# A change to a kernel

A Trainium2 kernel in raw Bass. Each change is traced through the code before it is run; then its result is given, and at the end why.

## The inputs

From the reference program:

~~~python
D_MODEL = 2048
BATCH = 1
SEQ = 256
DEPTH = 2
N_A_LAYERS = DEPTH // 2
N_B_LAYERS = DEPTH - N_A_LAYERS
SSM_WIDTH = D_MODEL // 2
SSM_GROUP = 16
SSM_GROUPS = SSM_WIDTH // SSM_GROUP
SSM_STATE = 64
DT_MIN = 0.001
DT_MAX = 0.1
N_HEADS = 16
HEAD_DIM = 128
N_KV_HEADS = 4
HEADS_PER_KV = N_HEADS // N_KV_HEADS
ATTN_WIDTH = N_HEADS * HEAD_DIM
KV_WIDTH = N_KV_HEADS * HEAD_DIM
N_BRANCH = 3
CMP_BLOCK = 32
CMP_STRIDE = 16
SEL_BLOCK = 64
N_SELECT = 16
WINDOW = 512
Q_BLOCK = 64
B_IN_WIDTH = ATTN_WIDTH * (1 + N_BRANCH) + N_BRANCH * N_HEADS
LN_EPS = 1e-5
DEEPNORM_ALPHA = (2 * DEPTH) ** 0.25
DEEPNORM_BETA = (8 * DEPTH) ** -0.25
MASK_VALUE = -1e30
FORCE_SCORE = 1e6
DEPTH_2 = 1
EPS = 1e-6
CHUNK = 64
A_HEADS = 8
A_DK = 128
A_DV = 128
A_WIDTH = A_HEADS * A_DV
B_QK_HEADS = 4
B_V_HEADS = 8
B_DK = 128
B_DV = 128
B_WIDTH = B_V_HEADS * B_DV
CONV = 4
B_CONV_CH = 2 * B_QK_HEADS * B_DK + B_WIDTH
MIX_WIDTH = A_WIDTH + B_WIDTH
P_HEADS = 8
N_KEYS = 128
P_DKEY = 256
def setup_inputs(seed=0):
    out = dict(first_inputs(seed))
    for name, value in second_inputs(seed + 1).items():
        if name != "x":
            out[name + "_2"] = value
    return out
def setup_inputs(seed=0):
    import zlib
    import numpy as np
    out = dict(_drawn_inputs(seed))
    spreads = {}
    factors = {'a_lam_re': 64.0,
     'a_lam_im': 29.016,
     'a_log_dt': 31.488,
     'a_b_re': 34.808,
     'a_b_im': 36.864,
     'a_c_re': 34.184,
     'a_c_im': 34.304,
     'a_b_glu': 61.037,
     'cmp_pos_k': 64.0,
     'cmp_pos_v': 8.0,
     'hgrn_norm_g_2': 57.886,
     'gdn_norm_g_2': 58.392,
     'final_norm_g_2': 24.596,
     'ffn_norm_g_2': 19.873}
    for name, (base, spread) in spreads.items():
        noise = np.random.default_rng([zlib.crc32(name.encode()), seed]).standard_normal(out[name].shape)
        drawn = base * np.exp(spread * noise) if base else spread * noise
        out[name] = jnp.asarray(drawn.astype(out[name].dtype))
    for name, factor in factors.items():
        out[name] = (out[name] * factor).astype(out[name].dtype)
    return out
~~~

## The kernel

This version passes the check below. Parts that the changes do not touch are left out, as marked.

~~~python
import itertools
from contextlib import ExitStack
import numpy as np
import concourse.bass as bass
from concourse import mybir
F32 = mybir.dt.float32
F32R = mybir.dt.float32r
BF16 = mybir.dt.bfloat16
U32 = mybir.dt.uint32
ALU = mybir.AluOpType
ACT = mybir.ActivationFunctionType
AX = mybir.AxisListType
# ... lines 13 to 18 left out
PIECE = 1024
RAW = 3
SLOTS = 6
BANKS = 3
BANK = 512
# ... lines 24 to 61 left out
LOW0 = RING0 + RAW * PIECE
WORK0 = LOW0 + SLOTS * PIECE // 2
X_HIGH = SLOTS * PIECE
# ... lines 65 to 76 left out
class Steps:
    def __init__(self, eng, own):
        self.eng, self.own, self.n = eng, own, {}
    def __call__(self, ins, sem=None):
# ... lines 81 to 84 left out
        self.eng.wait_ge(sem, self.n[key])
class Kernel:
    def __init__(self, nc, ctx, ins, out):
        self.nc, self.ctx, self.ins, self.out, self.part = nc, ctx, ins, out, []
        self.mem = ctx.enter_context(nc.sbuf_tensor("mem", [P, MEM], F32))
        self.rounded = ctx.enter_context(nc.sbuf_tensor("rounded", [P, ROUNDED], F32R))
        self.ps = ctx.enter_context(nc.psum_tensor("ps", [P, 8, BANK], F32))
        self.landed = [self.sem(f"piece_landed_{s}") for s in range(RAW)]
        self.high_done = self.sem("high_done")
        self.low_done = self.sem("low_done")
        self.multiplied = self.sem("multiplied")
# ... lines 96 to 102 left out
        self.part = []
# ... lines 104 to 110 left out
        self.part = []
        for s in self.steps.values():
            s.n = {id(s.own): s.n.get(id(s.own), 0)}
    def at(self, off, n):
        assert WORK0 + off + n <= MEM, (off, n)
        return self.mem[:, WORK0 + off:WORK0 + off + n]
    def split_x(self, low, at=0, n=KC * T):
        return self.rounded[:, X_HIGH + at:X_HIGH + at + n], self.at(low, n // 2).bitcast(BF16)
    def split_small(self, low, n, at=0):
        return self.rounded[:, SMALL_HIGH + at:SMALL_HIGH + at + n], self.at(low, n // 2).bitcast(BF16)
    def raw(self, s):
        return self.mem[:, RING0 + s * PIECE:RING0 + (s + 1) * PIECE]
    def parts(self, s):
        low = LOW0 + s * PIECE // 2
        return self.rounded[:, s * PIECE:(s + 1) * PIECE], self.mem[:, low:low + PIECE // 2].bitcast(BF16)
    def stepper(self, eng, own):
        key = id(own)
        if key not in self.steps:
            self.steps[key] = Steps(eng, own)
        self.steps[key].eng = eng
        return self.steps[key]
    def stream(self, sp, upto, ahead=RAW):
        upto = min(PIECES * upto + ahead, PIECES * AT_EXPERTS + RAW)
        while self.issued < upto:
# ... lines 135 to 139 left out
            groups = (end - i) // RAW
            if i >= RAW and groups >= 2:
                with sp.Fori(0, groups) as g:
                    for j in range(RAW):
                        sp.wait_ge(self.low_done, g * RAW + (i + j - RAW + 1))
                        sp.dma_start(self.raw((i + j) % RAW),
                                     src[bass.ds(g * RAW + (i + j + shift), 1)].rearrange("a p n -> (a p) n")
                                     ).then_inc(self.landed[(i + j) % RAW], 16)
                self.issued += groups * RAW
            else:
                if i >= RAW:
                    sp.wait_ge(self.low_done, i - RAW + 1)
                sp.dma_start(self.raw(i % RAW), src[i + shift]).then_inc(self.landed[i % RAW], 16)
                self.issued += 1
    def high(self, act, c, m=0, per=0):
        act.wait_ge(self.landed[c % RAW], (m * (per // RAW) + (c // RAW + 1)) * 16)
        if c >= SLOTS:
            act.wait_ge(self.multiplied, m * per + (c - SLOTS + 1))
        self.nc.scalar.copy(self.parts(c % SLOTS)[0], self.raw(c % RAW)).then_inc(self.high_done, 1)
    def low(self, dve, c, m=0, per=0):
        wh, wl = self.parts(c % SLOTS)
        dve.wait_ge(self.high_done, m * per + (c + 1))
        self.nc.vector.tensor_tensor(wl, self.raw(c % RAW), wh.bitcast(F32), ALU.subtract).then_inc(self.low_done, 1)
    def tiles(self, eng, n, body, loop=True):
        groups = n // BANKS if loop else 0
        done = 0
        if groups >= 2:
            with eng.Fori(0, groups) as g:
# ... lines 168 to 172 left out
    def piece_products(self, c, part, bank, act, kind):
        products = channel_products if kind == "channel" else token_products
        for n, (i, half, kk) in enumerate(KINDS[part % 2]):
# ... lines 176 to 182 left out
            a, b = products(self.parts(c % SLOTS), act, ws, xs)[i]
# ... lines 184 to 187 left out
    def piece(self, pe, c, act, kind):
        t, part = divmod(c, PIECES)
# ... lines 190 to 192 left out
        self.piece_products(c, part, t % BANKS, act, kind).then_inc(self.multiplied, 1)
    def multiply(self, pe, first, n, act, kind, ready=None):
        def body(t, j, g):
            bank = (first + j) % BANKS
            pe.wait_ge(self.bank_free, g * BANKS + (first + j + 1))
            for part in range(PIECES):
# ... lines 199 to 202 left out
                self.piece_products(c, part, bank, act, kind).then_inc(self.multiplied, 1)
        self.tiles(pe, n, body)
    def split_and_drain(self, eng, first, n, split, emit=None):
        def pieces(c, g):
            for part in range(PIECES):
                split(eng, PIECES * (first + c) + part, g, PIECES * BANKS)
        def drain(t, j, g):
            if emit:
                eng.wait_ge(self.multiplied, g * PIECES * BANKS + PIECES * (first + j + 1))
# ... lines 212 to 216 left out
        self.tiles(eng, n - 1, body, first > 0)
# ... lines 218 to 253 left out
class Residual:
# ... lines 255 to 258 left out
    def pieces(self, j):
        at = PIECES * (self.first + j)
        return range(at + (0 if j else RAW), at + PIECES)
# ... lines 262 to 264 left out
        for i, (to, name, layer) in enumerate(self.loads):
# ... lines 266 to 275 left out
    def first_high(self, act):
        for c in range(RAW):
            self.k.high(act, PIECES * self.first + c)
    def first_low(self, dve):
        for c in range(RAW):
# ... lines 281 to 300 left out
    def low(self, dve):
# ... lines 302 to 305 left out
        for j in range(n + 1):
# ... lines 307 to 309 left out
            if j:
                t = self.first + j - 1
                dve.wait_ge(k.multiplied, PIECES * (t + 1))
# ... lines 313 to 331 left out
def s5_mixer(k):
# ... lines 333 to 350 left out
    dense = [k.at(S5_M0 + 1024 * i, 1024) for i in range(2)]
    dense_at = [b_dense] + [dense[n % 2] for n in range(1, 7)] + [b_dense]
# ... lines 353 to 358 left out
    xs, z_done, g_high, g_low, sig_done, y_done, y_high, y_low = (k.sem(n) for n in (
        "x_rows z_silu g_high g_low sigmoids y_gated y_high y_low").split())
    rows_in, stats = k.sem("ln_rows"), k.at(LN_ST, 48)
    G0, A0, N_GA = PIECES * AT_GLU, PIECES * AT_A_OUT, PIECES * (N_GLU + N_A_OUT)
    half = lambda a, h: a[:, 1024 * h:1024 * h + 1024]
# ... lines 364 to 387 left out
    with nc.Block() as block:
        @block.sync
        def _(sp):
            for n in range(PIECES):
                sp.dma_start(x_raw[:, n * 1024:(n + 1) * 1024],
                             ins["x_t"][:, n * 1024:(n + 1) * 1024]).then_inc(x_in[n], 16)
                if n < RAW:
                    sp.dma_start(k.raw(n), ins["weights"][n]).then_inc(k.landed[n], 16)
                    k.issued += 1
            k.stream(sp, AT_GLU, ahead=2 * RAW)
# ... lines 398 to 401 left out
        def _(act):
# ... lines 403 to 438 left out
            make_dense(dense[1], b2, b_in_dense)
            a(nc.scalar.mul(ct[0][:, 1024:], ct[0][:, 1024:], -1.0), negated)
            def turned_out(l):
                for n in range(4):
                    act.wait_ge(turned, 4 * l + n + 1)
                    nc.scalar.copy(bt[l][:, n * BANK:(n + 1) * BANK], ps[:, 4 + n, :]).then_inc(b_copied, 1)
# ... lines 445 to 451 left out
            for t in range(N_A_IN):
# ... lines 453 to 457 left out
                act.wait_ge(k.multiplied, PIECES * (t + 1))
                dst, src = uz[:, t * BANK:(t + 1) * BANK], ps[:, t % BANKS, :]
# ... lines 460 to 507 left out
            for n in range(N_GLU):
                more(4 if n == 0 else 2)
                t = AT_GLU + n
                act.wait_ge(k.multiplied, PIECES * (t + 1))
# ... lines 512 to 523 left out
        def _(pe):
            def turn(l):
# ... lines 526 to 529 left out
                for n in range(4):
                    if l:
                        pe.wait_ge(b_copied, 4 * (l - 1) + n + 1)
                    for j in range(4):
                        at = n * BANK + j * P
# ... lines 535 to 567 left out
            def outputs(h, sp):
# ... lines 569 to 571 left out
                for jj in range(4):
                    j = 4 * h + jj
                    for l in range(STEP):
                        for c in range(2):
                            for s in (2 * sp, 2 * sp + 1):
                                i = 4 * j + s
                                at = c * BANK + ((s % 2) * 4 + jj) * NG
# ... lines 579 to 584 left out
            def gated_pieces(first, n, parts, low, glu):
                for t in range(first, first + n):
                    pe.wait_ge(k.bank_free, t + 1)
                    for part in range(PIECES):
# ... lines 589 to 591 left out
                        for i, kk, sub in itertools.product(range(3), range(ECH // PIECES), range(4 if glu else 2)):
                            c = part * (ECH // PIECES) + kk
                            if glu:
                                out = ps[:, t % BANKS + 3 * (sub // 2), (sub % 2) * T:(sub % 2) * T + T]
                                a, b = channel_products(k.parts(piece % SLOTS), parts,
                                                        slice(kk * 512 + sub * P, kk * 512 + sub * P + P),
                                                        slice(c * T, (c + 1) * T))[i]
                            else:
                                out = ps[:, t % BANKS + 3 * sub, :]
                                a, b = token_products(k.parts(piece % SLOTS), parts, slice(kk * 512, (kk + 1) * 512),
# ... lines 602 to 605 left out
                        mm.then_inc(k.multiplied, 1)
# ... lines 607 to 623 left out
            gated_pieces(AT_GLU, N_GLU, gel_parts, g_low, True)
# ... lines 625 to 630 left out
        def _(dve):
# ... lines 632 to 702 left out
            turn_by(0, dense[1], "cr", "ci")
# ... lines 704 to 789 left out
            for h in range(2):
                dve.wait_ge(g_high, h + 1)
                tt(half(gel_parts[1], h), half(gel, h), half(gel_parts[0], h).bitcast(F32), ALU.subtract).then_inc(g_low, 1)
# ... lines 793 to 805 left out
            for n in range(N_A_OUT):
# ... lines 807 to 809 left out
                dve.wait_ge(k.multiplied, PIECES * (t + 1))
# ... lines 811 to 843 left out
def attention(k):
# ... lines 845 to 884 left out
    def keys(tile, g, n):
        return kv[:, tile * BANK + g * T:tile * BANK + g * T + n]
    def values(tile, g, kb):
        at = (tile + g // 2) * BANK + kb * 256 + (g % 2) * HD
# ... lines 889 to 894 left out
    with nc.Block() as block:
# ... lines 896 to 1025 left out
        def _(act):
            a = k.stepper(act, k.astep)
            at = [0]
            def drain(s):
                act.wait_ge(k.multiplied, first + PIECES * (s + 1))
                if s < N_KV + 8:
                    to = (KV + s * BANK) if s < N_KV else QT + (s - N_KV) * BANK
                else:
                    m, b = divmod(s - N_KV - 8, 3)
                    to = Z + (8 * b + m) * BANK
                nc.scalar.copy(k.at(to, BANK), ps[:, (AT_KV + s) % BANKS, :]).then_inc(k.bank_free, 1)
# ... lines 1037 to 1053 left out
            def copy(i):
                tt, h = STEPS[i]
                act.wait_ge(turned, i + 1)
                if i >= 2:
                    act.wait_ge(o_ready, i - 1)
                n = 2 * (tt + 1) * P
                nc.scalar.copy(probT[i % 2][:, 0:n], ps[:, 5, 0:n]).then_inc(pt_ready, 1)
# ... lines 1061 to 1070 left out
            def silu(m, b0, b1):
                act.wait_ge(k.bank_free, drained(N_KV + 8 + 3 * m + b1 - 1))
                zs = z.rearrange("p (b w) -> p b w", b=3)[:, b0:b1, m * BANK:(m + 1) * BANK]
# ... lines 1074 to 1077 left out
            upto(RAW - HIGH_AHEAD)
# ... lines 1079 to 1117 left out
            def y_high(j):
                act.wait_ge(full, j + 1)
                act.wait_ge(k.multiplied, first + n_pieces - 3 + j // 2)
                nc.scalar.copy(mh[:, j * BANK:(j + 1) * BANK], ps[:, Y_BANKS[j], :]).then_inc(split, 1)
# ... lines 1122 to 1130 left out
        def _(dve):
# ... lines 1132 to 1138 left out
            def raise_source(i):
                dve.wait_ge(small_in, 64)
                dve.wait_ge(k.bank_free, drained(2 * i + 1))
                tiles = kv[:, 2 * i * BANK:(2 * i + 2) * BANK].rearrange("p (h t) -> p h t", t=T)
# ... lines 1143 to 1176 left out
            def copy(i):
                tt, h = STEPS[i]
                s = st[i % 2]
                if i >= 2:
                    dve.wait_ge(o_read, i - 1)
                dve.wait_ge(e_ready, i + 1)
                v(nc.vector.reciprocal(s[:, 6:8], s[:, 4:6]))
                v(tt_(s[:, 8:10], s[:, 6:8], gate[:, tt * 48 + 16 + h:tt * 48 + 48:16], ALU.mult))
                dve.wait_ge(c_turned, i + 1)
                v(nc.vector.tensor_copy(cT[i % 2][0:NCMP, :], ps[0:NCMP, 6 + i % 2, 384:512]), ct_ready)
# ... lines 1187 to 1205 left out
            for n in range(PIECES):
                upto(min(n + 1, RAW) - LOW_AHEAD)
# ... lines 1208 to 1246 left out
            def y_low(j):
                dve.wait_ge(split, j + 1)
                tt_(ml[:, j * BANK:(j + 1) * BANK], ps[:, Y_BANKS[j], :], mh[:, j * BANK:(j + 1) * BANK].bitcast(F32),
# ... lines 1250 to 1283 left out
def second_mixers(k):
# ... lines 1285 to 1307 left out
    half = lambda a, f: a[:, f * 1024:(f + 1) * 1024]
# ... lines 1309 to 1351 left out
    with nc.Block() as block:
# ... lines 1353 to 1560 left out
        def _(act):
            a = k.stepper(act, k.astep)
            at = [0]
            def drain(s):
                act.wait_ge(k.multiplied, first + PIECES * (s + 1))
# ... lines 1566 to 1587 left out
            def turn_out(n):
                b, tt = divmod(n, 2)
                act.wait_ge(turned, n + 1)
                nc.scalar.copy(tok[:, tt * D + b * BANK:tt * D + (b + 1) * BANK],
# ... lines 1592 to 1600 left out
            upto(RAW - HIGH_AHEAD)
# ... lines 1602 to 1644 left out
            for n in range(4):
                act.wait_ge(qk_turned, n + 1)
                nc.scalar.copy(qkt[:, n * BANK:(n + 1) * BANK], ps[:, 4 + n, :]).then_inc(qk_copied, 1)
# ... lines 1648 to 1705 left out
            for n in range(4):
                act.wait_ge(kturned, n + 1)
                nc.scalar.copy(ktok[:, n * BANK:(n + 1) * BANK], ps[:, 4 + n, :]).then_inc(kt_ready, 1)
            upto(AT_CHUNKS + 1)
            roots(1)
            for tt in range(TT):
                upto(AT_CHUNKS + CHUNK_GAP * (NCH * (tt + 1) - 1) + 1)
                act.wait_ge(ho_ready, NCH * (tt + 1))
                for n in range(2):
                    a(nc.scalar.copy(mix[:, tt * D + n * BANK:tt * D + (n + 1) * BANK], ps[:, 6 + n, :]), ho_copied)
# ... lines 1716 to 1721 left out
            def mix_high(i):
                b = MIX_TURN[i]
                act.wait_ge(full, i + 1)
                act.wait_ge(k.multiplied, first + n_pieces - 3 + b // 2)
                nc.scalar.copy(mh[:, b * BANK:(b + 1) * BANK], ps[:, MIX_BANKS[i], :]).then_inc(split, 1)
# ... lines 1727 to 1750 left out
        def _(dve):
# ... lines 1752 to 1792 left out
            for n in range(PIECES):
                upto(min(n + 1, RAW) - LOW_AHEAD)
# ... lines 1795 to 2000 left out
                new = st[(cc + 1) % 2]
                d3 = ps[:, 4:6, :].rearrange("p b n -> p (b n)").rearrange("p (h d) -> p h d", h=AH)
                n3 = new.rearrange("p (h d) -> p h d", h=AH)
                f = fac.rearrange("p (h n) -> p h n", h=AH)[:, :, cc:cc + 1].to_broadcast([P, AH, P])
                dve.wait_ge(ds_ready, cc + 1)
                if cc == 0:
                    v(tt_(n3, d3, f, ALU.mult), hs_ready)
                else:
                    if cc >= 2:
                        dve.wait_ge(ho_ready, cc)
                    v(tt_(n3, st[cc % 2].rearrange("p (h d) -> p h d", h=AH), d3, ALU.add))
                    v(tt_(n3, n3, f, ALU.mult), hs_ready)
                if cc == 0:
                    dve.wait_ge(squared, 16)
                    means(1)
                if cc == 3:
                    dve.wait_ge(gains_in, 16)
                    dve.wait_ge(root, 1)
                    one_over(1)
            for tt in range(TT):
                rooted(1, tt)
                upto(AT_CHUNKS + CHUNK_GAP * HG_CH + tt)
            dve.wait_ge(squared, 32)
            means(0)
            dve.wait_ge(k.bank_free, drained(23))
            gate(1, 0)
            upto(AT_CHUNKS + CHUNK_GAP * HG_CH + 2)
            gate(1, 1)
            upto(AT_CHUNKS + CHUNK_GAP * HG_CH + 3)
            dve.wait_ge(root, 2)
            one_over(0)
            for tt in range(TT):
                rooted(0, tt)
                upto(AT_CHUNKS + CHUNK_GAP * HG_CH + 4 + tt)
            upto(n_pieces)
            def gates_of(n):
                dve.wait_ge(k.bank_free, drained(24 + n))
                for tt in range(TT):
                    gate(0, tt, 256 * n, 256)
            def mix_low(i):
                b = MIX_TURN[i]
                dve.wait_ge(split, i + 1)
                tt_(ml[:, b * BANK:(b + 1) * BANK], ps[:, MIX_BANKS[i], :],
                    mh[:, b * BANK:(b + 1) * BANK].bitcast(F32), ALU.subtract).then_inc(low, 1)
            for n in range(3):
                gates_of(n)
            tail.first_low(dve)
            for i in range(3):
                mix_low(i)
            gates_of(3)
            for i in range(3, 8):
                mix_low(i)
            tail.low(dve)
def token_head(k, base, tt, h):
    return k.at(base + (h // 2) * BANK + tt * 256 + (h % 2) * P, P)
WG, HN_LOW, YACC = 0, 32768, H3
QRY, SUBK, SC, CAND = 8192, 12288, 14336, 18432
TOPS = 22528
LOWEST = -3.0e38
LEAD, HELD = 16, 5
STORED = LEAD - HELD
HELD_BANK = (2, 3, 4, 5, 0)
PER_GROUP = 4
GATE_GROUPS = T // PER_GROUP
E1T, E2T, GT = (YACC + T * i for i in range(3))
GROWS, GCOLS, GDIST = YACC + 768, YACC + 2304, YACC + 3840
GATE_BANK = (6, 7, 1)
CANDS = 80
SECTIONS = ((0, 0, 2, 16), (32, 2, 2, 8), (48, 4, 4, 4), (64, 8, 8, 2))
def sixteen(k, v, values, out, index):
    vector = k.nc.vector
    v(vector.max(out[:, 0:8], values))
    v(vector.max_index(index[:, 0:8], out[:, 0:8], values))
    v(vector.match_replace(values, out[:, 0:8], values, LOWEST))
    v(vector.max(out[:, 8:16], values))
    v(vector.max_index(index[:, 8:16], out[:, 8:16], values))
def peer(k):
    nc, ps = k.nc, k.ps
    hT = k.split_x(HN_LOW)
    h3, hn, f_st = k.at(H3, 4096), k.at(0, 4096), k.at(FFN_ST, 64)
    k.h3_rows = nc.dram_tensor("h3_rows", (P, TT * D), F32, kind="Internal").ap()
    k.spilled, f_mean, f_root, normed, h_full, h_high, h_low = (k.sem("fn_" + n) for n in (
        "rows_spilled means roots rows turned high low").split())
    final, f_rows = k.at(0, 4096), k.at(4096, 2048)
    fin_in, fin_squared, fin_mean, fin_root, fin_recip, fin_scaled, out_first, out_second, out_stored = (
# ... lines 2086 to 2091 stand in the diff
    at = lambda i, n=512: k.at(TOPS + 512 * i, n)
    top, top_i, top_f = at(0), at(1).bitcast(U32), at(2)
    best, pos, half_u, e1, e2, gate, pf = (at(3 + i, 256) for i in range(7))
    pos, half_u = pos.bitcast(U32), half_u.bitcast(U32)
    s16 = at(10, 16)
    steps16 = k.at(TOPS + 512 * 10 + 256, 256)
    big = k.at(TOPS + 512 * 11, 4096)
    w, w_t = k.at(WG, 32768), k.at(WG, 32768).rearrange("p (i t) -> p t i", t=T)
    y = k.at(YACC, 4096)
    e1t, e2t, gt = (k.at(o, T) for o in (E1T, E2T, GT))
    rows = [k.at(GROWS + 512 * b, 512) for b in range(3)]
    cols = [k.at(GCOLS + 512 * b, 512) for b in range(3)]
    gparts = [k.split_small(P + 256 * i - WORK0, 512, 512 * i) for i in range(2)]
    keys_in, copied, sums, raised, e_done, chosen, turned, e_out = (k.sem("pq_" + n) for n in (
        "keys copied sums raised exps chosen turned turned_out").split())
    dist = [k.at(GDIST + P * b, P) for b in range(2)]
    rows_ready, last_row, cols_ready, product, placed, merged = (k.sem("gm_" + n) for n in (
        "rows_ready last_row_ready cols_ready product placed merged").split())
    stored, gelu_done, gated, g_high, g_low, y_full, y_free, reloaded = (k.sem("ex_" + n) for n in (
# ... lines 2111 to 2117 stand in the diff
    LAST_BANK = (3, 1, 2, 0, 4, 5, 6, 7)
    LAST_WAIT = (PAIRS - 2, PAIRS - 2, PAIRS - 1, PAIRS) + tuple(8 * WITH_UP - 3 + i for i in range(4))
    def u_piece(j, part):
        return E0 + PIECES * (j if j < LEAD else 2 * j - LEAD) + part
    def v_piece(j, part):
        return E0 + PIECES * (LEAD + (2 * j + 1 if j < WITH_UP else WITH_UP + j)) + part
    def u_tile(j):
        return max(2 * j - 1, 0)
    def v_tile(j):
        return min(2 * j + 2, 2 * PAIRS - 1)
    def slot_of(j):
        return w[:, j * 512:(j + 1) * 512]
# ... lines 2130 to 2140 stand in the diff
    with nc.Block() as block:
        @block.sync
        def _(sp):
            def load(c, tile, part, m=0, looped=False):
                sp.wait_ge(k.low_done, m * PER + (c - RAW + 1))
                at_ = PIECES * tile + part
                src = (k.ins["experts"][bass.ds(m * PER + at_, 1)].rearrange("a p n -> (a p) n") if looped
                       else k.ins["experts"][at_])
                sp.dma_start(k.raw(c % RAW), src).then_inc(k.landed[c % RAW], 16)
            def step(j, m, looped):
                if j == WITH_UP + 4:
                    sp.dma_start(f_rows, k.ins["final_norm_g_2"]).then_inc(fin_in, 16)
                if j < WITH_UP:
                    for part in range(PIECES):
                        load(u_piece(j + LEAD, part), u_tile(j + LEAD), part, m, looped)
                for part in range(PIECES):
                    load(v_piece(j, part), v_tile(j), part, m, looped)
            sp.dma_start(k.h3_rows, h3).then_inc(k.spilled, 16)
            sp.dma_start(subk, k.ins["sub_keys"]).then_inc(keys_in, 16)
            k.stream(sp, AT_EXPERTS, ahead=0)
            for j in range(LEAD):
                for part in range(PIECES):
                    load(u_piece(j, part), u_tile(j), part)
            run(sp, step)
            sp.wait_ge(out_first, 2)
            sp.dma_start(k.out[:, 0:D], final[:, 0:D]).then_inc(out_stored, 16)
            sp.wait_ge(out_first, 3)
            sp.wait_ge(out_second, 1)
            sp.dma_start(k.out[:, D:2 * D], final[:, D:2 * D]).then_inc(out_stored, 16)
            sp.wait_ge(out_stored, 16 * TT)
        @block.tensor
        def _(pe):
            def scores(h):
                pe.wait_ge(k.bank_free, AT_WQ + h + 1 + BANKS)
                if h >= 5:
                    pe.wait_ge(copied, h - 4)
                for tt in range(TT):
                    for c in (2 * h, 2 * h + 1):
                        to = tt * 256 + (c % 2) * P
                        mm = nc.tensor.matmul(ps[:, 3 + h % 5, to:to + P], qry[:, c * T + tt * P:c * T + tt * P + P],
                                              subk[:, c * P:(c + 1) * P], start=True, stop=True)
                mm.then_inc(sums, 1)
            def up_piece(c, part, bank, m=0, looped=False):
                pe.wait_ge(k.low_done, m * PER + (c + 1))
                for n, (i, half, kk) in enumerate(KINDS[part % 2]):
                    kc = part * (KC // PIECES) + kk
                    a, b = channel_products(k.parts(c % SLOTS), hT,
                                            slice(kk * 256 + half * P, kk * 256 + half * P + P),
                                            slice(kc * T, (kc + 1) * T))[i]
                    if looped and i == 1:
                        b = packed[:, kc * T:(kc + 1) * T]
                    mm = nc.tensor.matmul(ps[:, bank, half * T:half * T + T], a, b,
                                          start=(part == 0 and n == 0),
                                          stop=(part == PIECES - 1 and n == len(KINDS[0]) - 1), skip_group_check=True)
                mm.then_inc(k.multiplied, 1)
            def up(j, m, looped):
                if j == LEAD and not looped:
                    pe.wait_ge(placed, GATE_GROUPS - 1)
                elif j >= LEAD:
                    pe.wait_ge(gated, m * BODY + (j - 2))
                elif j >= 3:
                    pe.wait_ge(stored, j - 2)
                for part in range(PIECES):
                    up_piece(u_piece(j, part), part, j % 3, m, looped)
            def held_piece(n):
                i, part = divmod(n, PIECES)
                if part == 0:
                    if HELD_BANK[i] < 3:
                        pe.wait_ge(stored, STORED)
                    else:
                        pe.wait_ge(e_out, 3)
                up_piece(u_piece(STORED + i, part), part, HELD_BANK[i])
            def turn(i):
                pe.wait_ge(chosen, i + 1)
                if i == 0:
                    pe.wait_ge(copied, PH)
                for tt in range(TT):
                    mm = nc.tensor.transpose(ps[:, 3 + i, tt * P:(tt + 1) * P], (e1, e2, gate)[i][:, tt * P:(tt + 1) * P],
                                             k.ident)
                mm.then_inc(turned, 1)
            def gates(n):
                b = n % 3
                pe.wait_ge(rows_ready, n + 1)
                pe.wait_ge(last_row, n + 1)
                pe.wait_ge(cols_ready, n + 1)
                if n == 2:
                    pe.wait_ge(stored, STORED)
                if n >= 3:
                    pe.wait_ge(placed, n - 2)
                for j in range(PER_GROUP):
                    mm = nc.tensor.matmul(ps[:, GATE_BANK[b], j * P:(j + 1) * P], rows[b][:, j * P:(j + 1) * P],
                                          cols[b][:, j * P:(j + 1) * P], start=True, stop=True)
                mm.then_inc(product, 1)
            def down(j, m, looped):
                pe.wait_ge(g_low, m * BODY + (j + 1))
                if j == 0 and not looped:
                    pe.wait_ge(gated, LEAD)
                    pe.wait_ge(placed, GATE_GROUPS)
                for part in range(PIECES):
                    c = v_piece(j, part)
                    pe.wait_ge(k.low_done, m * PER + (c + 1))
                    for tt in range(TT):
                        n = 8 * j + 2 * part + tt
                        if j == WITH_UP:
                            pe.wait_ge(gated if 2 * part + tt < 4 else y_free,
                                       LAST_WAIT[2 * part + tt])
                        elif j < WITH_UP and (looped or n >= 4):
                            pe.wait_ge(y_free, m * 8 * BODY + (n - 3))
                        bank = 4 + n % 4 if j < WITH_UP else LAST_BANK[2 * part + tt]
                        for i, half in itertools.product((0, 1, 2) if tt == 0 else (2, 1, 0), range(2)):
# ... lines 2251 to 2256 stand in the diff
                                                        i == 2 - 2 * tt),
                                                  skip_group_check=True)
                        mm.then_inc(k.multiplied if tt else y_full, 1)
            def step(j, m, looped):
                if j < WITH_UP:
                    up(j + LEAD, m, looped)
                down(j, m, looped)
                if j == BODY - 1 and not looped:
                    pe.wait_ge(pack_done, PIECES)
            k.turn_rows(pe, hn, normed, h_full, AT_WQ)
            pe.wait_ge(keys_in, 16)
            for h in range(PH):
                if h == 0:
                    for part in range(PIECES):
                        pe.wait_ge(h_low, TT * (part + 1))
                        k.piece(pe, PIECES * AT_WQ + part, hT, "channel")
                else:
                    k.multiply(pe, AT_WQ + h, 1, hT, "channel")
                if h:
                    scores(h - 1)
            up(0, 0, False)
            scores(PH - 1)
            for j in range(1, STORED):
                up(j, 0, False)
            for i in range(3):
                turn(i)
            piece = 0
            for n in range(GATE_GROUPS):
                if early_slot(n):
                    held_piece(piece)
                    piece += 1
                gates(n)
            run(pe, step)
        @block.scalar
        def _(act):
            a = k.stepper(act, k.astep)
            early = iter(range(E0, E0 + PIECES * (LEAD + 1)))
            def high(n):
                for _, c in zip(range(n), early):
                    k.high(act, c)
            def copy(h):
                act.wait_ge(sums, h + 1)
                nc.scalar.copy(sc.rearrange("p (t n) -> p t n", t=TT)[:, :, h * 256:(h + 1) * 256],
                               ps[:, 3 + h % 5, :].rearrange("p (t n) -> p t n", t=TT)).then_inc(copied, 1)
            def gelu(c, bank, m=0):
                act.wait_ge(k.multiplied, m * PER + (c + 1))
                nc.scalar.activation(ps[:, bank, :], ps[:, bank, :], ACT.Gelu).then_inc(gelu_done, 1)
            def held_gelu(i):
                gelu(u_piece(STORED + i, PIECES - 1), HELD_BANK[i])
            def row(n):
                b, t = n % 3, n * PER_GROUP + PER_GROUP - 1
                if n == 0:
                    act.wait_ge(e_out, 3)
                if n >= 3:
                    act.wait_ge(product, n - 2)
                a(nc.scalar.activation(dist[n % 2], k.iota, ACT.Abs, bias=e1t[:, t:t + 1], scale=-1.0))
                nc.scalar.activation(rows[b][:, PER_GROUP * P - P:], dist[n % 2], ACT.Relu, bias=gt[:, t:t + 1],
                                     scale=-2.0).then_inc(last_row, 1)
            def place(n):
                act.wait_ge(merged, n + 1)
# ... lines 2317 to 2322 stand in the diff
                act.wait_ge(gated, m * BODY + (j + 1))
                if looped or j >= 2:
                    act.wait_ge(k.multiplied, m * PER + (v_piece(j - 2, PIECES - 1) + 1))
# ... lines 2326 to 2334 stand in the diff
                    for part in range(PIECES):
                        cols = slice(part * PIECE, (part + 1) * PIECE)
                        nc.scalar.copy(packed[:, cols], tops(hT[0], cols.start, cols.stop)).then_inc(pack_done, 1)
            act.wait_ge(f_mean, 1)
            nc.scalar.activation(f_st[:, 20:22], f_st[:, 18:20], ACT.Sqrt).then_inc(f_root, 1)
            for c in range(PIECES * AT_WQ, PIECES * AT_WQ + RAW):
                k.high(act, c)
            k.copy_turned(act, hT, h_full, h_high, AT_WQ)
            k.high(act, PIECES * AT_WQ + RAW)
            for h in range(PH):
                if h + 1 < PH:
                    for c in range(PIECES * (AT_WQ + h + 1), PIECES * (AT_WQ + h + 2)):
                        k.high(act, c)
                else:
                    high(PIECES)
                act.wait_ge(k.multiplied, PIECES * (AT_WQ + h + 1))
                nc.scalar.copy(qry[:, h * BANK:(h + 1) * BANK], ps[:, (AT_WQ + h) % BANKS, :]).then_inc(k.bank_free, 1)
                if h:
                    copy(h - 1)
            for j in range(STORED):
                high(PIECES)
                act.wait_ge(k.multiplied, u_piece(j, PIECES - 1) + 1)
                nc.scalar.activation(slot_of(j), ps[:, j % 3, :], ACT.Gelu).then_inc(stored, 1)
                if j == 0:
                    copy(PH - 1)
                if j == 6:
                    act.wait_ge(raised, 1)
                    nc.scalar.activation(gate, gate, ACT.Exp).then_inc(e_done, 1)
            piece = 0
            high(1)
            row(0)
            row(1)
            for n in range(GATE_GROUPS):
                if n + 2 < GATE_GROUPS:
                    row(n + 2)
                if early_slot(n):
                    high(1)
                    if piece and piece % PIECES == 0:
                        held_gelu(piece // PIECES - 1)
                    piece += 1
                place(n)
            held_gelu(HELD - 1)
            act.wait_ge(k.spilled, 16)
            act.dma_start(y, k.h3_rows).then_inc(reloaded, 16)
            run(act, step)
            nc.scalar.activation(fin[:, 24:26], fin[:, 16:18], ACT.Sqrt)
            for n in range(2 * PIECES):
                part, tt = divmod(n, TT)
                act.wait_ge(y_free, 8 * WITH_UP + n + 1)
                to = tt * D + part * BANK
                a(nc.scalar.activation(k.at(FIN_SQ, BANK),
                                       y[:, to:to + BANK], ACT.Square,
                                       accum_out=fin[:, 4 * tt + part:4 * tt + part + 1]), fin_squared)
            act.wait_ge(fin_mean, 1)
            nc.scalar.activation(fin[:, 12:14], fin[:, 10:12], ACT.Sqrt).then_inc(fin_root, 1)
            act.wait_ge(fin_recip, 1)
            act.wait_ge(fin_scaled, 2 * (PIECES - 1))
            nc.scalar.mul(final[:, D:D + 3 * BANK], final[:, D:D + 3 * BANK], fin[:, 15:16]).then_inc(out_second, 1)
        @block.vector
        def _(dve):
            v = k.stepper(dve, k.vstep)
            tt_, ts_ = nc.vector.tensor_tensor, nc.vector.tensor_scalar
            early = iter(range(E0, E0 + PIECES * (LEAD + 1)))
            def low(n):
                for _, c in zip(range(n), early):
                    k.low(dve, c)
            def best_row(h, n):
                r = (n // 2) * 16 + 2 * h + n % 2
                sixteen(k, v, sc[:, r * P:(r + 1) * P], top[:, r * 16:(r + 1) * 16], top_i[:, r * 16:(r + 1) * 16])
            def best_keys(h):
                dve.wait_ge(copied, h + 1)
                for n in range(4):
                    best_row(h, n)
                    low(1)
            for at_, i0, ni, nj in SECTIONS:
                v(ts_(starts[:, i0:i0 + ni], k.iota[:, 0:ni], float(nj), float(at_), ALU.mult, ALU.add))
            v(nc.vector.memset(limit, 31))
            v(nc.vector.tensor_reduce(f_st[:, 16:18], f_st[:, 0:16].rearrange("p (t n) -> p t n", t=TT), AX.X, ALU.add))
            v(ts_(f_st[:, 18:20], f_st[:, 16:18], 1.0 / D, EPS, ALU.mult, ALU.add), f_mean)
            dve.wait_ge(f_root, 1)
# ... lines 2415 to 2417 left out
            for n in range(PIECES):
                if n < RAW:
# ... lines 2420 to 2422 left out
            for h in range(PH):
                for n in range(PIECES):
                    if h or n >= RAW:
# ... lines 2426 to 2439 left out
            t4 = top.rearrange("p (n a j) -> p n a j", a=2, j=TOPK)
# ... lines 2441 to 2514 left out
            def collect(j, m, looped, part):
                for tt in range(TT):
                    n = 8 * min(j, WITH_UP) + 2 * part + tt
                    bank = 4 + n % 4 if j < WITH_UP else LAST_BANK[2 * part + tt]
                    if tt:
                        dve.wait_ge(k.multiplied, m * PER + (v_piece(j, part) + 1))
                    else:
                        dve.wait_ge(y_full, m * PIECES * BODY + (PIECES * j + part + 1))
                    if looped or n:
                        dve.wait_ge(y_free, m * 8 * BODY + n)
                    a = tt * D + part * BANK
                    nc.vector.tensor_tensor(y[:, a:a + BANK], y[:, a:a + BANK], ps[:, bank, :],
                                            ALU.add).then_inc(y_free, 1)
                    if j == PAIRS - 1 and part < PIECES - 1:
                        if part == 0 and tt == 0:
                            dve.wait_ge(fin_in, 16)
                        dve.wait_ge(y_free, 8 * WITH_UP + 2 * part + tt + 1)
                        v(tt_(final[:, a:a + BANK], y[:, a:a + BANK], f_rows[:, part * BANK:(part + 1) * BANK], ALU.mult),
                          fin_scaled)
            def step(j, m, looped):
                if looped or 1 <= j <= WITH_UP:
                    gates_of = w[:, bass.ds(m * (512 * BODY) + (j + LEAD - 1) * 512, 512)]
                    dve.wait_ge(gelu_done, m * BODY + (j + HELD))
                    tt_(gates_of, ps[:, (j + LEAD - 1) % 3, :], gates_of, ALU.mult).then_inc(gated, 1)
                high, low_ = gparts[j % 2]
                dve.wait_ge(g_high, m * BODY + (j + 1))
                tt_(low_, w[:, bass.ds(m * (512 * BODY) + j * 512, 512)], high.bitcast(F32),
                    ALU.subtract).then_inc(g_low, 1)
                if j < WITH_UP:
                    for part in range(PIECES):
                        k.low(dve, v_piece(j, part), m, PER)
                for part in range(PIECES):
                    if j < PAIRS - 1:
                        for u in {0: (0, 1), 1: (2,), 2: (3,), 3: ()}[part]:
                            k.low(dve, v_piece(j, PIECES) + u, m, PER)
                    if j == 0 and part == 0 and not looped:
                        dve.wait_ge(reloaded, 16)
                    if j < WITH_UP or j == PAIRS - 1:
                        collect(j, m, looped, part)
            run(dve, step)
            dve.wait_ge(y_free, 8 * (WITH_UP + 1))
# ... lines 2556 to 2560 left out
            def last_part(tt):
                at = slice(tt * D + 3 * BANK, (tt + 1) * D)
                nc.vector.scalar_tensor_tensor(out=final[:, at], in0=y[:, at], scalar=fin[:, 14 + tt:15 + tt],
                                               in1=f_rows[:, 3 * BANK:], op0=ALU.mult, op1=ALU.mult).then_inc(out_first, 1)
            ts_(final[:, 0:3 * BANK], final[:, 0:3 * BANK], fin[:, 14:15], None, ALU.mult).then_inc(out_first, 1)
# ... lines 2566 to 2573 left out
def host_arrays(v):
    f = np.float32
    v = {name: np.asarray(a) for name, a in v.items()}
    def tiles(w, width):
        kk, n = w.shape
        w = w.reshape(PIECES, kk // P // PIECES, P, n // width, width).transpose(3, 0, 2, 1, 4)
        return w.reshape(PIECES * (n // width), P, PIECE)
# ... lines 2581 to 2604 left out
    u = u.reshape(PAIRS, PIECES, P, PIECE)
    vt = v["peer_v_2"][0].reshape(P, PAIRS, 2, PIECES, D // PIECES).transpose(1, 3, 0, 2, 4)
    vt = vt.reshape(PAIRS, PIECES, P, PIECE)
    experts = np.empty((2 * PAIRS, PIECES, P, PIECE), f)
# ... lines 2609 to 2615 left out
    arrays = {
        "x_t": rows(np.ascontiguousarray(x.T)), "x_rows": rows(x),
        "weights": np.concatenate(weights), "experts": experts.reshape(2 * PAIRS * PIECES, P, PIECE),
# ... lines 2619 to 2657 left out
~~~

## The check

Each version is built for the chip and then run in the instruction-level simulator with its race detector on. The run must end, and the outputs must be finite and agree with the reference within bounds. A version can fail by a data race, a semaphore race, a deadlock, NaN or inf, wrong values, a read of memory that it has not written, or a refusal by the build. The simulator fills memory that was never written with NaN and refuses most reads of bytes that still belong to an earlier tile.

## Change 1, to the kernel above

~~~diff
--- before.py
+++ after.py
@@ -2086,6 +2086,7 @@
         k.sem("fin_" + n) for n in "rows squares means roots reciprocals scaled first second stored".split())
     fin = k.at(6144, 64)
     packed, pack_done = k.at(WG, 2048).bitcast(BF16), k.sem("ex_packed")
+    v_tops = [k.at(WG + 2048 + PIECE // 2 * part, PIECE // 2).bitcast(BF16) for part in range(SLOTS)]
     qry, subk, sc = k.at(QRY, 4096), k.at(SUBK, 2048), k.at(SC, 4096)
     cand, starts = k.at(CAND, 16 * CANDS), k.at(CAND + 16 * CANDS, 16)
     limit = k.at(CAND + 16 * CANDS + 16, 1).bitcast(U32)
@@ -2111,7 +2112,7 @@
         "stored gelu_done gated g_high g_low y_full y_free rows_reloaded").split())
     E0 = PIECES * AT_EXPERTS
     WITH_UP = PAIRS - LEAD
-    BODY = 6
+    BODY, UNROLLED = 6, 2
     rounds = WITH_UP // BODY
     PER = 2 * PIECES * BODY
     r3 = lambda a: a.rearrange("p (n j) -> p n j", j=TOPK)
@@ -2130,11 +2131,16 @@
     def run(eng, step):
         for j in range(BODY):
             step(j, 0, False)
-        with eng.Fori(1, rounds) as m:
+        for m in range(1, UNROLLED):
+            for j in range(BODY):
+                step(j, m, True)
+        with eng.Fori(UNROLLED, rounds) as m:
             for j in range(BODY):
                 step(j, m, True)
         for j in range(WITH_UP, PAIRS):
             step(j, 0, False)
+    def dense(j, m):
+        return j > WITH_UP or j < WITH_UP and (not isinstance(m, int) or m >= UNROLLED)
     def early_slot(n):
         count = PIECES * HELD
         return n * count // GATE_GROUPS != (n - 1) * count // GATE_GROUPS
@@ -2251,6 +2257,8 @@
                             a, b = token_products(k.parts(c % SLOTS), gparts[j % 2],
                                                   slice(half * BANK, (half + 1) * BANK),
                                                   slice(half * T + tt * P, half * T + tt * P + P))[i]
+                            if i == 2 and dense(j, m):
+                                b = v_tops[c % SLOTS][:, half * BANK:(half + 1) * BANK]
                             mm = nc.tensor.matmul(ps[:, bank, :], a, b,
                                                   start=(j <= WITH_UP and half == 0 and i == 2 * tt),
                                                   stop=((j < WITH_UP or j == PAIRS - 1) and half == 1 and
@@ -2317,6 +2325,12 @@
                 nc.scalar.copy(w_t[:, n * PER_GROUP:(n + 1) * PER_GROUP, 2 * STORED:],
                                ps[:, GATE_BANK[n % 3], :].rearrange("p (j i) -> p j i", i=P)[:, :, 2 * STORED:]
                                ).then_inc(placed, 1)
+            def top(j, part, m):
+                c = v_piece(j, part)
+                act.wait_ge(g_low, BODY * (UNROLLED - 1) + 4)
+                act.wait_ge(k.landed[c % RAW], (m * (PER // RAW) + (c // RAW + 1)) * 16)
+                act.wait_ge(k.multiplied, m * PER + (c - SLOTS + 1))
+                nc.scalar.copy(v_tops[c % SLOTS], k.raw(c % RAW))
             def step(j, m, looped):
                 if looped or 1 <= j <= WITH_UP:
                     gelu(u_piece(j + LEAD - 1, PIECES - 1), (j + LEAD - 1) % 3, m)
@@ -2326,9 +2340,13 @@
                 nc.scalar.copy(gparts[j % 2][0], w[:, bass.ds(m * (512 * BODY) + j * 512, 512)]).then_inc(g_high, 1)
                 if j < WITH_UP:
                     for part in range(PIECES):
+                        if dense(j, m):
+                            top(j, part, m)
                         k.high(act, v_piece(j, part), m, PER)
                 if j < PAIRS - 1:
                     for part in range(PIECES):
+                        if j >= WITH_UP:
+                            top(j + 1, part, m)
                         k.high(act, v_piece(j, PIECES) + part, m, PER)
                 if j == BODY - 1 and not looped:
                     act.wait_ge(g_low, 4)
~~~

### Trace

1. The diff, hunk by hunk.
 - `v_tops`: six bf16 views at `WG + 2048 + 512 * part`, 512 fp32 words each. With `WG = 0` they cover work words 2048 to 5119.
 - `UNROLLED = 2` joins `BODY = 6`.
 - `run`: round 1 is now plain Python with `looped=True`; the `Fori` runs from 2. New predicate `dense(j, m)`.
 - `down`: for `i == 2` and dense, operand `b` becomes a slice of `v_tops[c % SLOTS]`.
 - `top` on the scalar engine: waits on `g_low`, `landed`, `multiplied`, then copies `k.raw(c % RAW)` into `v_tops[c % SLOTS]`.
 - scalar `step`: calls `top` before `k.high` for V pieces, in the loop and in the tail.

2. Constants. `w` has 32768 words in slots of 512, so 64 pairs: `PAIRS` = 64, `LEAD` = 16, `WITH_UP` = 48, `rounds` = 8, `PER` = 48. The prologue runs pairs 0 to 5, the Python round m=1 runs 6 to 11, the `Fori` m=2..7 runs 12 to 47, and the tail runs 48 to 63. No pair is lost or repeated.

3. Do plain integers work in the `looped=True` code? `bass.ds(m * PER + at_, 1)` and `bass.ds(m * (512 * BODY) + j * 512, 512)` take integers; the latter already does so at m=0. For m=1 and j=0 the gate slot read is 6 and `gates_of` is slot 21, and `gated` is asked for 1*6 + 1 = 7. At m=1, `up` reads `packed`, after `pack_done >= 4` at the end of the prologue on PE. This closes.

4. Does each dense read find a `top` that wrote the same piece? Loop pairs 12 to 47: `dense` is true because m is not an int, and `top(j, part, m)` runs before `k.high(v_piece(j, part))`. Pair 48: `dense(48, 0)` is false. Its pieces are raised in pair 47's second loop, where `j < WITH_UP`, so no `top`; PE uses the ordinary operand. Pair 49: raised at j=48 with `top(49, part, 0)`, and `dense` is true. Pair 63: raised at j=62. Writers and readers match. PE's `low_done` wait for piece c follows `high_done` for c, which the scalar engine increments in the copy after `top`; that engine's queue is strict FIFO, and the `high` copy is issued behind the `top` copy. The read of raw is before the `high` too, so raw reuse after `low_done` is covered likewise.

5. Is a `v_tops` slot rewritten while PE still reads it? `top` waits `multiplied >= m * PER + (c - SLOTS + 1)`, that is, until piece c-6, the last possible user of slot c % 6, has been multiplied. Matmuls complete in program order. Between `v_tops` users this closes.

6. Do the new writes hit gates still needed? Words 2048 to 5119 are gate slots 4 to 9. Pair 9 is m=1, j=3, and its DVE split raises `g_low` to 6 + 4 = 10. `top` waits `BODY * (UNROLLED - 1) + 4` = 10. The scalar engine's own read of slot 9 precedes that through `g_high`. The gate multiply touches slot `6m + j + 15`, at least 27 at m=2. `packed` is words 0 to 2047, disjoint. This closes exactly.

7. Operand kind for `i == 2`: `b` is a bf16 view of 512 columns, and one matmul output fits one 2 KiB bank. The definition of `token_products` is left out, so its pairing of dtypes at `i == 2` is not printed. The existing `packed` substitution has the same form, but that decides nothing about this one. `v_tops` is SBUF, legal for the scalar write and the PE read.

8. Does anything else live in words 2048 to 5119 during pairs 48 to 63? The printed line is `final, f_rows = k.at(0, 4096), k.at(4096, 2048)`, with the same base as `WG = 0`. So `final` is words 0 to 4095 and `f_rows` words 4096 to 6143. `v_tops[0..3]` are 2048 to 4095, the second half of `final`. `v_tops[4]` is 4096 to 4607 and `v_tops[5]` is 4608 to 5119, both inside `f_rows`. `fin` at 6144 is clear.

9. When is `f_rows` loaded? SP runs `if j == WITH_UP + 4: sp.dma_start(f_rows, ...).then_inc(fin_in, 16)`, at pair 52, with no wait of its own. The preceding SP wait was for `load(v_piece(51, 3))`: `low_done >= c - 2`. That shows pieces through c-3 split, not multiplied. Writing c for `v_piece(51, 3)`, `v_tops` holders among pieces c-5 to c may still be unread by PE, and pieces c-2 onwards are not yet raised.

10. Is the DMA ordered against later `top` writes? Pairs 52 to 63 contribute 48 consecutive pieces, so residues 4 and 5 each occur eight times, whatever `E0 % 6` is. Each writes `v_tops[4]` or `v_tops[5]`. The scalar engine waits on `landed`, `g_low` and `multiplied`; none is `fin_in`. `landed` comes from later DMAs of the same queue, and the Trainium skill's page on DMA states that an increment lands only after every earlier write from its SDMA engine; that orders the `top` writes that wait for those DMAs, but no PE read of an earlier piece. The only `fin_in` wait is on DVE, at pair 63, part 0. Hence PE's reads of `v_tops[4]` and `v_tops[5]` for pieces raised before the load are unordered with the SP write of `f_rows`.

11. Could some later wait repair the values? If the DMA lands early, `top` for pieces up to pair 63 overwrites words 4096 to 5119 with bf16 expert data, and `final = y * f_rows[:, part * BANK:...]` for parts 0 and 1 multiplies by that. If it lands late, PE multiplies by norm gains. Neither schedule is right.

12. The `final` overlap: at pair 63, part 0, tt=1, DVE writes `final[:, 2048:2560]`, which is `v_tops[0]`. It waits for piece `v_piece(63, 0)` multiplied, while pieces of parts 1 to 3 may still be read by PE from slots 0 to 3. At least some of these residues are among the last three pieces unless they are exactly 4 and 5 plus one; this is a second unordered pair, dependent on `E0 % 6` for which part meets it.

13. Weighing. The loop rounds, gate reuse and slot recycling hold. The tail does not: the `f_rows` DMA shares bytes with `v_tops[4]` and `v_tops[5]`, with nothing between it and PE's reads of the pieces raised before it. The unordered access occurs at pair 52, before the wrong product reaches any output, so the race detector should speak first; wrong values would follow behind it. The forecast is a data race.

Verdict before the run: it fails with a data race (chance of passing: 4 in 100).

### Result

The version failed with a data race.

~~~text
RaceCondition: Single-core race (core 0)
READ(mem) without proper synchronization with prior op WRITE(mem) that updates fin_rows to 16, but this READ only waited on fin_rows >= 0 since its last clear or decrement (10 increments before that are not counted). The prior op is SDMA packets on HWDGE queue of SP (qSPDynamicHW) engines 0,1,2,3,4,5,6,7,8,9,10,11,12,13,14,15 (#929 on engine 0).
Prior Instruction I-19297 :  SP DMACopy out=[dt.float32@mem_set+10896:[[45776, 128], [1, 2048]]] in=[dt.float32@final_norm_g_2_set:[[2048, 128], [1, 2048]]] queue=qSPDynamicHW mode=Copy oob_is_err=True cce_op=AluOpType.bypass single_packet=False ant_dge_precooked=True  update:S[fin_rows]+=16
Current Instruction I-25715 :  PE Matmult out=[dt.float32@ps_set+2048:[[4096, 128], [1, 512]]] in=[dt.bfloat16@mem_set+21792:[[91552, 128], [1, 512]], dt.bfloat16@mem_set+256:[[91552, 128], [1, 128]]] start_tensor_calc=False stop_tensor_calc=False tile_size=(128, 128) tile_position=(0, 0) 
~~~

## Trying a fix

Steps 8 to 10 found this. The SP write starts at 10896 in fp32 words, the PE read at 21792 in bf16: the same address, base of `f_rows` and `v_tops[4]`. Step 12's `final` overlap needs mending too; moving both spares the gate-limited `v_tops`.

~~~diff
--- before.py
+++ after.py
@@ -2082,5 +2082,5 @@
     k.spilled, f_mean, f_root, normed, h_full, h_high, h_low = (k.sem("fn_" + n) for n in (
         "rows_spilled means roots rows turned high low").split())
-    final, f_rows = k.at(0, 4096), k.at(4096, 2048)
+    final, f_rows = k.at(8192, 4096), k.at(0, 2048)
     fin_in, fin_squared, fin_mean, fin_root, fin_recip, fin_scaled, out_first, out_second, out_stored = (
         k.sem("fin_" + n) for n in "rows squares means roots reciprocals scaled first second stored".split())
@@ -2401,5 +2401,5 @@
                 act.wait_ge(y_free, 8 * WITH_UP + n + 1)
                 to = tt * D + part * BANK
-                a(nc.scalar.activation(k.at(FIN_SQ, BANK),
+                a(nc.scalar.activation(k.at(5120, BANK),
                                        y[:, to:to + BANK], ACT.Square,
                                        accum_out=fin[:, 4 * tt + part:4 * tt + part + 1]), fin_squared)
~~~

`f_rows` takes the words of `packed`, whose last reads at pair 47 precede pair 52's load through `multiplied`, `high_done` and `low_done`. `final` takes gate slots 16 to 23, spent long before pair 63. `FIN_SQ` is not printed, so the squares go to words 5120 to 5631, between `v_tops` and `fin`, and cannot meet `final`. What remains is the unprinted pairing in `token_products` and a left-out line that relies on the old offsets; both seem unlikely to fail. Chance of passing: 85 in 100.

The patched version passed the check.

The run shows that the three moves together clear the check; on a chip the patched version was not run. It cures the fault: `f_rows`, `final` and the squares share no bytes with `v_tops`, no wait is added, and all of the change stays. Moving the squares from `FIN_SQ`, whose value is left out, was a precaution that no run tested alone. The forecast's "both seem unlikely to fail" guessed at left-out lines. That the `final` overlap "needs mending too" was not shown: it races for only one of three residues, as counted below.

## Why change 1 failed

Bytes may be given to a new use only if each of its accesses is ordered against every access of the old use that it conflicts with; a semaphore orders only what waits on it, directly or through another engine's later signal. Before change 1, words 4096 to 6143 were gate slots 8 to 11, already split when SP issued the load at pair 52, so the load needed no wait of its own. A chip would be harmed too (not run): the Trainium skill's page on DMA says only the full completion count shows that data has landed, and later `v_tops` copies would overwrite gains that `final` needs.

The trace in hindsight. The forecast of a data race was right. Steps 8 and 10 decided it, with the missing wait that step 9 found.

Step 9, "pieces c-2 onwards are not yet raised", is false: `low_done >= c - 2` leaves c-2 and c-1 unproven, and they may be raised. Its holders "c-5 to c" are off too: with c-3 raised, only pieces through c-9 are known to be multiplied, so c-8 onwards may be unread.

Step 12, "at least some", is overstated. Pair 63 starts at residue `(E0 + 508) % 6`, which is 0, 2 or 4; only 4 races, and the value of `AT_EXPERTS` is not printed. The patched version moves `final`, so that doubt is gone there.

Step 7 left open the pairing in `token_products`; the message shows both matmul inputs as bf16.

To carry over. When a change places a buffer over memory that earlier work has finished with, check every other name mapped to those words, including one loaded by a late DMA, and look for an order between that DMA and each access to the new buffer: for a load from SP, that engine must come after the earlier compute accesses, and the later ones after the load's semaphore, or after that of a later SP DMA on the same SDMA engines, directly or through another engine's signal.
